# A change to a kernel

A Trainium2 kernel in raw Bass. Each change is traced through the code before it is run; then its result is given, and at the end why.

## The inputs

From the reference program:

~~~python
D_MODEL = 1024
BATCH = 1
SEQ = 512
DEPTH = 1
HEAD_DIM = 64
DIFF_HEADS = 4
DIFF_V_DIM = 2 * HEAD_DIM
DSA_HEADS = 4
DSA_LATENT = 128
DSA_V_DIM = 64
IDX_HEADS = 8
IDX_DIM = 32
DSA_TOPK_MAX = 256
MOBA_HEADS = 4
MOBA_BLOCK = 256
MOBA_TOPK_MAX = 3
N_BUCKETS = 32
MAX_DISTANCE = 128
N_BIAS_HEADS = DIFF_HEADS + DSA_HEADS + MOBA_HEADS
D_FF = 4 * D_MODEL
Q_BLOCK = 128
MOBA_Q_CHUNK = 32
EPS = 1e-6
A_Q = DIFF_HEADS * 2 * HEAD_DIM
A_K = DIFF_HEADS * 2 * HEAD_DIM
A_V = DIFF_HEADS * DIFF_V_DIM
B_Q = DSA_HEADS * DSA_LATENT
B_KV = DSA_LATENT
B_IQ = IDX_HEADS * IDX_DIM
B_IK = IDX_DIM
B_IW = IDX_HEADS
C_QKV = MOBA_HEADS * HEAD_DIM
G_COLS = 3 * D_MODEL
SPLIT_SIZES = (A_Q, A_K, A_V, B_Q, B_KV, B_IQ, B_IK, B_IW, C_QKV, C_QKV, C_QKV, G_COLS)
IN_COLS = A_Q + A_K + A_V + B_Q + B_KV + B_IQ + B_IK + B_IW + 3 * C_QKV + G_COLS
DEPTH_2 = 2
DEEPNORM_ALPHA = (2 * DEPTH_2) ** 0.25
DEEPNORM_BETA = (8 * DEPTH_2) ** -0.25
LN_EPS = 1e-5
CONV_CH = D_MODEL
def setup_inputs(seed=0):
    out = dict(first_inputs(seed))
    for name, value in second_inputs(seed + 1).items():
        if name != "x":
            out[name + "_2"] = value
    return out
def setup_inputs(seed=0):
    import zlib
    import numpy as np
    out = dict(_drawn_inputs(seed))
    spreads = {}
    factors = {'norm_mix': 4.771,
     'gate_b': 8.0,
     'diff_subln': 7.499,
     'dsa_kv_norm': 8.0,
     'norm_mlp': 3.163,
     'even_conv_b_2': 8.0,
     'even_conv_ln_g_2': 8.0,
     'even_conv_ln_b_2': 8.0,
     'even_ssm_conv_b_2': 8.0,
     'even_d_skip_2': 8.0,
     'even_ssm_norm_g_2': 8.0,
     'odd_head_norm_g_2': 8.0}
    for name, (base, spread) in spreads.items():
        noise = np.random.default_rng([zlib.crc32(name.encode()), seed]).standard_normal(out[name].shape)
        drawn = base * np.exp(spread * noise) if base else spread * noise
        out[name] = __import__('jax').numpy.asarray(drawn.astype(out[name].dtype))
    for name, factor in factors.items():
        out[name] = (out[name] * factor).astype(out[name].dtype)
    return out
~~~

## The kernel

This version passes the check below. Parts that the changes do not touch are left out, as marked.

~~~python
import math
from contextlib import ExitStack
import numpy as np
import concourse.bass as bass
from concourse import mybir
F32 = mybir.dt.float32
F32R = mybir.dt.float32r
ALU = mybir.AluOpType
ACT = mybir.ActivationFunctionType
AX = mybir.AxisListType
P = 128
D = 1024
# ... lines 13 to 26 left out
COL_AQ, COL_AK, COL_AV, COL_BQ = 0, 512, 1024, 1536
# ... lines 28 to 48 left out
RAW_SLOTS = 5
HIGH_SLOTS = 3
SPLIT_AHEAD = HIGH_SLOTS - 1
ARENA = 25728
HALF = S // 2
# ... lines 54 to 59 stand in the diff
    nf = np.maximum(n, 1).astype(np.float32)
    half = BUCKETS // 2
    large = half + (np.log(nf / np.float32(half)) / np.float32(math.log(128 / half)) * np.float32(half)).astype(np.int32)
    return np.where(n < half, n, np.minimum(large, BUCKETS - 1))
# ... lines 64 to 80 left out
class Progress:
    def __init__(self, sem, name, known):
        self.sem, self.name, self.known = sem, name, known
        self.count, self.marks = 0, {}
    def up(self, *mark, by=1):
        self.count += by
        if mark:
            self.marks[mark] = self.count
        return by
# ... lines 90 to 94 left out
    def wait_ge(self, progress, *mark):
        value = mark[0] if isinstance(mark[0], int) else progress.at(*mark)
        if value > self.seen.get(progress.name, 0):
            self.seen[progress.name] = value
            self.e.wait_ge(progress.sem, value)
class Ring:
    def __init__(self, name, bufs, rings, after=None):
        self.bufs, self.after, self.known = bufs, after, rings.known and rings.known[name]
        self.place, self.freed, self.n = {}, {}, 0
        self.holds, self.out, self.before = [None] * len(bufs), set(), {}
# ... lines 105 to 123 left out
        self.before[key] = progress.name, count
# ... lines 125 to 141 left out
    def of(self, *key):
        return self.bufs[0 if self.known is None else self.known["place"][key]]
    def free(self, progress, *key):
        self.freed[key] = progress.name, progress.count
# ... lines 146 to 154 left out
        self.split, self.first, self.final, self.pair, self.apart = split, first, final, pair, apart
# ... lines 156 to 168 left out
def plan(A):
    w_in, even, odd, e_out = A["w_in"][0], A["even_w_in_2"][0], A["odd_w_in_2"][0], A["even_w_out_2"][0]
    ada = [Unit("ada", m, [A["ada_w"][0][:, m * P:(m + 1) * P]], split=False) for m in range(48)]
    rest = iter(ada[16:ADA_LATE])
    plans = {"ada first": ada[:16]}
    project = (columns_of("av", w_in, COL_AV, 512, "X0", lead=True) + columns_of("aq", w_in, COL_AQ, 512, "X0")
# ... lines 175 to 190 left out
    fill = iter(columns_of("cq", w_in, COL_CQ, 256, "X0") + columns_of("ck", w_in, COL_CK, 256, "X0")
                + branch(0, A["w_br_a"][0], "ya"))
    for i in range(6):
        plans["index", i] = [next(fill), next(rest)]
    for i in range(17):
        plans["moba", i] = [u for u in (next(fill, None) if i % 4 or i in (8, 12) else None,) if u]
    fill = iter(branch(2, A["w_br_c"][0], "yc"))
    for i in range(17):
        plans["dsa", i] = [next(fill)] if i else []
        plans["dsa", i] += [next(rest)] if i % 4 < 2 else []
    assert not next(rest, None) and not next(fill, None)
    units = branch(1, A["w_br_b"][0], "yb")
    plans["b first"], plans["b second"], plans["b fill"] = units[:1], units[1:2], ada[ADA_LATE:ADA_LATE + 3]
    plans["branch b"] = []
    late = iter(ada[ADA_LATE + 3:])
    for u in units[2:]:
        plans["branch b"] += [u] + ([next(late)] if u.name == "branch" and u.m % KC < 5 else [])
    def before_norm(stage, units):
        plans[stage] = units[:-TAIL]
# ... lines 210 to 213 left out
    before_norm("w_o", columns_of("wo", A["w_o"][0], 0, D, "X1", lead=True))
    def mlp(stage, w1, w2, x):
        plans[stage, "ff1"] = after_norm((stage, "ff1"), columns_of(("ff1", stage), w1, 0, FF, x))
        parts = [(w2[i * D:(i + 1) * D, :], ("f", stage, i)) for i in range(4)]
        before_norm((stage, "ff2"), in_parts(("ff2", stage), parts, (range(4), range(4, KC - TAIL), range(KC - TAIL, KC))))
    mlp(0, A["w_ff1"][0], A["w_ff2"][0], "X2")
# ... lines 220 to 226 left out
    def memory(li):
        m = ("mem", li)
        return iter([Step(("memory", li), k) for k in range(0, KC, 2)]
                    + columns_of(("mv", li), A["xa_w_v_2"][li], 0, D, m, MEM)
                    + columns_of(("mk", li), A["xa_w_k_2"][li], 0, D, m, MEM))
    zs, kv = iter(columns_of("z", even, EV_Z, D, "X3")), memory(0)
    for c in range(NT):
        for q4 in range(5):
            plans["scan", c, q4] = [next(zs)] if q4 == 1 or (q4 == 3 and c < 2) else []
    plans["gated", 0] = list(zs)
    plans["gated", 1] = [next(kv) for _ in range(6)]
    plans["gated", 2] = [next(kv) for _ in range(2)]
    plans["y out"] = columns_of("yout", e_out[D:2 * D, :], 0, D, "y2", lead=True)
    for k in range(KC):
        plans["conv norm", k] = [next(kv) for _ in range(2 if k < 4 else 1)]
    assert not next(kv, None)
    before_norm((1, "out"), columns_of(("out", 1), e_out[0:D, :], 0, D, "X4", lead=True))
    def mixer_out(stage, units, kv):
        plans[stage, "out"] = []
        for n, u in enumerate(units):
            plans[stage, "out"].append(u)
            if n >= len(units) // 2 and not u.pair:
                plans[stage, "out"].append(next(kv))
        for k in range(KC):
            plans[stage, "norm", k] = [next(kv)]
        plans[stage, "kv"] = list(kv)
    def cross(stage, li, x):
        qs = columns_of(("xq", li), A["xa_w_q_2"][li], 0, D, x)
# ... lines 255 to 259 left out
        for i in range(17):
            plans[stage, "att", i] = [u for u in (next(left, None) if i % 2 == 0 or i >= 12 else None,) if u]
        before_norm((stage, "o"), columns_of(("xo", li), A["xa_w_o_2"][li], 0, D, ("o", li), lead=True))
    cross(1, 0, "X5")
    mlp(1, A["mlp_w1_2"][0], A["mlp_w2_2"][0], "X6")
    units = iter(after_norm("gla", columns_of("oq", odd, OD_Q, 512, "X7") + columns_of("ok", odd, OD_K, 512, "X7")))
    plans["gla low"] = [Unit("low", 0, [odd[:, OD_LOW:OD_LOW + GLA_RANK]], "X7")]
    for hd in range(4):
        plans["gla gate", hd] = [u for u in (next(units, None), next(units, None)) if u]
# ... lines 269 to 271 left out
    for t in range(NT):
        plans["gla att", t] = [next(gs)]
    for n in range(2 * NT):
        plans["gla scan", n] = [u for u in (next(gs, None),) if u]
    mixer_out(2, columns_of(("out", 2), A["odd_w_out_2"][0], 0, D, "X8", lead=True), memory(1))
    cross(2, 1, "X9")
    mlp(2, A["mlp_w1_2"][1], A["mlp_w2_2"][1], "X10")
    every = [u for stage in plans.values() for u in stage if isinstance(u, Unit)]
    for name, us in plans.items():
        if name[-1] == "lead":
            first = every.index(us[0])
# ... lines 283 to 288 stand in the diff
        if u.raw is None:
            u.raw, raws = raws % RAW_SLOTS, raws + 1
        if u.split and u.high is None:
            u.high, highs = highs % HIGH_SLOTS, highs + 1
        u.raw_before, raw_users[u.raw] = raw_users.get(u.raw), u
        if u.split:
            u.high_before, high_users[u.high] = high_users.get(u.high), u
# ... lines 296 to 301 stand in the diff
    with ctx:
        def sb(name, shape, dtype=F32):
            return ctx.enter_context(nc.sbuf_tensor(name, shape, dtype))
        progresses = {}
        def signal(name):
            known = None if schedule is None else schedule["marks"][name]
            progresses[name] = Progress(ctx.enter_context(nc.semaphore("s_" + name)), name, known)
# ... lines 309 to 315 stand in the diff
        d_pack = [signal(f"pack{n}") for n in range(5)]
        d_flip = [signal(f"flip{n}") for n in range(NT)]
        rings = Rings(progresses, schedule and schedule["rings"])
        plans, units, unit_of = plan(A)
# ... lines 320 to 327 left out
                    nc.alloc_sbuf_tensor_at(name + "_r", [P, words], F32R, offset=start))
        def area_of(a, off):
            return a[:, off:off + KC * WC]
        arena, arena_r = two_views("arena", ARENA)
# ... lines 332 to 337 stand in the diff
        wsmall = sb("wsmall", [P, KC, 16])
        stat = sb("stat", [P, 3, S])
        sq = sb("sq", [P, 2, S])
        eps_t = sb("eps", [P, 4])
# ... lines 342 to 351 left out
        flip = const[:, 3 * P + 2 * S:4 * P + 2 * S]
        banks = [ctx.enter_context(nc.psum_tensor(f"ps{i}", [P, 512], F32)) for i in range(8)]
        def area(off, *shape, r=False):
            n = int(np.prod(shape))
            assert off + n <= ARENA, (off, shape)
            v = (arena_r if r else arena)[:, off:off + n]
# ... lines 358 to 364 left out
        def flat(u, r):
            return raw_slots[u.raw][r][:, 0:u.kc * u.cols]
# ... lines 367 to 369 left out
        att = Ring("att", banks[4:8], rings)
# ... lines 371 to 374 left out
        before = None
        EVEN_SQ = ("conv", "g0", "g1")
        for st in ("mix", "n0", "r0", "r1", "conv", "g0", "g1") + tuple((i, j) for i in (1, 2) for j in range(3)):
# ... lines 378 to 383 left out
        packs, _ = area(o1, 6, P)
# ... lines 385 to 393 left out
        for n, names in enumerate(pack_lists):
# ... lines 395 to 398 left out
        conv_rows = A["even_conv_w_2"][0].rearrange("t (m p) -> (t m) p", p=P)
        def pack_rows(name):
            a = A[name]
# ... lines 402 to 404 left out
        def columns(name, m, k):
            n, at, _ = col[name]
# ... lines 407 to 431 left out
        bias, o = area(o, 12, S)
# ... lines 433 to 450 left out
        dl = lamb[:, P:P + 256]
        pr = lamb[:, 32:96]
        lam = lamb[:, 96:100]
# ... lines 454 to 473 left out
        XW_ = S + SSM_CONV - 1
# ... lines 475 to 482 left out
        raw, o = area(o, 3, XW_)
# ... lines 484 to 531 left out
        ot, _ = area(0, NT, D)
# ... lines 533 to 593 left out
        def sync_program(e):
            w = Once(e)
            e.dma_start(xin, A["x"][0].rearrange("(t p) n -> p t n", p=P)).then_inc(d_x.sem, d_x.up("x", by=16))
            w.wait_ge(pool, "packs zero")
            for name, _ in pack_lists[0]:
                n, at, rows = col[name]
                e.dma_start(packs[at:at + rows, n, :], pack_rows(name)).then_inc(d_pack[n].sem, d_pack[n].up("all", by=16))
            e.dma_start(lamb[0:BUCKETS, 0:12], A["rel_bias"]).then_inc(d_table.sem, d_table.up("table", by=16))
            e.dma_start(onehot, A["c_onehot"]).then_inc(d_onehot.sem, d_onehot.up("onehot", by=16))
            for u in units:
                if u.raw == RAW_SLOTS:
                    w.wait_ge(pe, "unit", u.room.n)
                if u.raw_before:
                    old = u.raw_before
                    if old.name == "ada" and of_ada(old) == "dve":
                        w.wait_ge(dve, "ada sum", old.m)
# ... lines 610 to 612 left out
                for d in u.dram:
                    dst = chunks(raw_slots[u.raw][0], u.kc, u.cols)[:, :, c:c + d.shape[1]]
                    e.dma_start(dst, d.rearrange("(k p) n -> p k n", p=P)).then_inc(
                        d_raw[u.raw].sem, d_raw[u.raw].up("unit", u.n, by=16))
                    c += d.shape[1]
            for t in range(NT):
                for half in range(2):
                    w.wait_ge(act if half else dve, "out", t, half)
                    e.dma_start(out[0, t * P:(t + 1) * P, half * 512:(half + 1) * 512],
                                ot[:, t, half * 512:(half + 1) * 512]).then_inc(d_out.sem, d_out.up("all", by=16))
            w.wait_ge(d_out, "all")
            w.wait_ge(d_strip, "strip")
        def tensor_program(e):
# ... lines 626 to 670 left out
            def lead_products(us, half, sums=None):
                hs = HALVES[half]
                outs = [(lin.of(*u.out) if half else bank_of(u))[:, hs] for u in us]
                for k in range(KC):
                    for u, b in zip(us, outs):
                        hi, lo = chunks(high_flat(u), u.kc, u.cols), chunks(flat(u, 1), u.kc, u.cols)
                        xh, _ = chunk_of(u, k)
# ... lines 678 to 684 left out
                for u, b in zip(us, outs):
                    hi = chunks(high_flat(u), u.kc, u.cols)
                    for k in range(KC):
                        _, xl = chunk_of(u, k)
# ... lines 689 to 715 left out
            def products(us):
                outs = [bank_of(u)[0:u.cols, 0:u.tokens] for u in us]
                for k in range(us[0].kc):
                    for u, b in zip(us, outs):
# ... lines 720 to 723 left out
                        e.matmul(b, hi[:, k, :], xh, start=u.first and k == 0, stop=False)
# ... lines 725 to 730 left out
            def ada_total(m):
                b, freed = att_now[0].take("ada", m)
                w.wait_ge(*freed)
                w.wait_ge(dve, "ada sum", m)
                two_parts(b[:, 0:1], m)
            def two_parts(b, m):
                e.matmul(b, ada_ring.of(m)[:, 0, :], ones[:, 0:1], start=True, stop=False)
                e.matmul(b, ada_ring.of(m)[:, 1, :], ones[:, 0:1], start=False, stop=True).then_inc(pe.sem, pe.up("ada", m))
                ada_ring.free(pe, m)
            def ada_column(u, b):
                wt = chunks(flat(u, 0), KC, P)
                w.wait_ge(d_raw[u.raw], "unit", u.n)
# ... lines 743 to 746 left out
            def ada_first(u, b):
                if u.m % 2 == 0:
                    return
                ada_column(u, b[:, u.m:u.m + 1])
                w.wait_ge(dve, "ada sum", u.m - 1)
                two_parts(b[:, u.m - 1:u.m], u.m - 1)
# ... lines 753 to 757 left out
            def memory_turn(li, k):
                b, freed = att_now[0].take("mem", li, k)
                w.wait_ge(*freed)
                w.wait_ge(d_mem[li], "mem")
                for kk in range(2):
                    for t in range(2):
                        last = e.transpose(b[:, kk * MEM + t * P:kk * MEM + (t + 1) * P],
# ... lines 765 to 771 stand in the diff
                        memory_turn(u.name[1], u.m)
                    elif u.name == "ada" and of_ada(u) == "pe":
                        ada_column(u, late_bank[0][:, u.m:u.m + 1])
                    elif u.name == "ada":
                        if u.m > 16:
                            ada_total(u.m - 1)
                    elif u.apart:
                        for half in range(2):
                            tail_products(u, half)
                    else:
                        group = [u, steps.pop(0)] if u.pair else [u]
                        products(group)
                        for v in group:
                            if v.name in TURNED:
                                flush()
                                turning.append(v)
# ... lines 788 to 828 left out
            def flip_over(h):
                b, freed = att.take("flip", h)
                w.wait_ge(*freed)
                w.wait_ge(d_flip[h % NT], "flip", h)
                e.matmul(b[:, :], flip, flips[h % NT], start=True, stop=True).then_inc(pe.sem, pe.up("flip", h))
# ... lines 834 to 847 stand in the diff
                w.wait_ge(*freed)
                for progress, *mark in marks:
                    w.wait_ge(progress, *mark)
                e.matmul(b[:, 0:(qt + 1) * P], q, k, start=True, stop=True).then_inc(pe.sem, pe.up("s", *key))
# ... lines 852 to 860 left out
            def weigh(key, b, v, first, final):
                w.wait_ge(act, "pt", *key, NT - 1)
                for kt in range(NT):
                    last = e.matmul(b[:, kt * P:S], v(kt), PT[:, kt, kt * P:S], start=first and kt == 0,
# ... lines 865 to 911 left out
            def block_out(h):
                if h % 2 == 0:
                    _, freed = att_out.take("o", "c", h // 2)
# ... lines 915 to 1191 left out
        def scalar_program(e):
# ... lines 1193 to 1196 left out
            def copy(o, i, *mark, scale=1.0):
                return e.activation(o, i, ACT.Copy, scale=scale).then_inc(act.sem, act.up(*mark))
            def round_ahead(n):
                while rounded[0] <= split_to[n]:
                    u = units[rounded[0]]
                    rounded[0] += 1
                    if u.split:
                        w.wait_ge(d_raw[u.raw], "unit", u.n)
                        if u.room:
                            w.wait_ge(pe, "unit", u.room.n)
                        if u.high_before:
                            w.wait_ge(pe, "unit", u.high_before.n)
                        e.activation(high_flat(u), flat(u, 0), ACT.Copy).then_inc(act.sem, act.up("high", u.n))
# ... lines 1210 to 1241 left out
            def rms(st, n, eps, o):
# ... lines 1243 to 1245 left out
                e.activation(o, b[:, :], ACT.Ln, bias=eps_t[:, eps:eps + 1], scale=1.0 / n).then_inc(act.sem, act.up())
# ... lines 1247 to 1255 left out
            def rstd_half(st, half):
                hs = HALVES[half]
                if st in BLOCK_NORMS:
# ... lines 1259 to 1265 left out
                    e.activation(o, o, ACT.Ln, bias=eps_t[:, 1:2]).then_inc(act.sem, act.up())
                else:
                    o = stat[:, 0, hs]
                    w.wait_ge(pe, "q", st, half)
                    e.activation(o, att4.of("q", st, half)[:, 0:HALF], ACT.Ln, bias=eps_t[:, 0:1], scale=1.0 / D).then_inc(
# ... lines 1271 to 1300 left out
            def layer_rstd(st):
                w.wait_ge(dve, "var", st)
                e.activation(rstd, rstd, ACT.Ln, bias=eps_t[:, 1:2]).then_inc(act.sem, act.up())
                w.wait_ge(act, act.count)
                e.activation(rstd, rstd, ACT.Exp, scale=-0.5).then_inc(act.sem, act.up("rstd", st))
            def evacuate(u):
# ... lines 1307 to 1326 left out
                elif name == "gate":
# ... lines 1328 to 1331 left out
                    e.activation(g, b, ACT.Tanh, bias=gbh[:, m:m + 1], scale=0.5).then_inc(act.sem, act.up("tanh", m))
# ... lines 1333 to 1350 left out
                elif name == "xbc":
# ... lines 1352 to 1355 left out
                    copy(r[:, SSM_CONV - 1:], b, "raw", m)
# ... lines 1357 to 1370 left out
            def xbc_half(m):
                b = lin.of("xbc", m)
                w.wait_ge(dve, "short conv", m)
                e.activation(xbc[:, m, :], b[:, :], ACT.Identity, bias=hb12[:, m:m + 1], scale=0.5).then_inc(
# ... lines 1375 to 1377 left out
                e.activation(s, b[:, :], ACT.Tanh, bias=hb12[:, m:m + 1], scale=0.5).then_inc(
# ... lines 1379 to 1389 left out
            def run_steps(steps):
                steps = list(steps)
                while steps:
                    u = steps.pop(0)
                    if isinstance(u, Step):
                        if u.name != "ada end":
                            memory_part(u.name[1], u.m)
                        continue
                    round_ahead(u.n)
                    evacuate(u)
                    if u.pair:
                        evacuate(steps.pop(0))
            def run(stage):
                run_steps(plans[stage])
            e.dma_start(const[:, :], A["c_square"]).then_inc(d_const.sem, d_const.up("const", by=16))
            w.wait_ge(pool, "packs zero")
            for n in (1, 2):
                for name, _ in pack_lists[n]:
                    _, at, rows = col[name]
                    e.dma_start(packs[at:at + rows, n, :], pack_rows(name)).then_inc(d_pack[n].sem, d_pack[n].up("all", by=16))
            e.dma_start(packs[:, 3, :], conv_rows[0:P, :]).then_inc(d_pack[3].sem, d_pack[3].up("all", by=16))
            e.dma_start(packs[0:CONV_W * KC - P, 4, :], conv_rows[P:CONV_W * KC, :]).then_inc(
                d_pack[4].sem, d_pack[4].up("all", by=16))
            w.wait_ge(dve, "vec", 0)
            e.activation(cond[:, :, 0], columns("c", 0, KC), ACT.Tanh, scale=0.5).then_inc(act.sem, act.up("cond tanh"))
            for k in range(KC):
                w.wait_ge(pe, "hx", k)
                copy(hT[:, k, :], att.of("hx", k)[:, :], "hx", k)
                att.free(act, "hx", k)
            for k in range(KC):
                square("mix", k, hT[:, k, :], act, "hx", k)
            rms("mix", D, 0, stat[:, 0, :])
            for c0, c1 in STRIP_PARTS:
                w.wait_ge(pe, "strip", c0)
# ... lines 1424 to 1442 stand in the diff
                    act.sem, act.up("xh", "X0", k))
# ... lines 1444 to 1450 stand in the diff
                e.activation(row, row, ACT.Exp, bias=st[:, 0:1], accum_out=st[:, 1:2]).then_inc(act.sem, act.up("exp", *key))
            def rows_turned(key, qt, *before):
                w.wait_ge(pe, "t", *key)
                if before:
                    w.wait_ge(pe, *before)
                copy(PT[:, 0:qt + 1, qt * P:(qt + 1) * P],
                     att_now[0].of("t", *key)[:, 0:(qt + 1) * P].rearrange("p (a b) -> p a b", b=P), "pt", *key)
                att_now[0].free(act, "t", *key)
            for i in range(17):
# ... lines 1460 to 1479 left out
                if i == 14:
                    w.wait_ge(pe, "kv turn")
                    copy(kv, att.of("kv turn")[:, :].rearrange("p (a b) -> p a b", b=P), "kv")
# ... lines 1483 to 1503 left out
            def weights_of(key, qt):
# ... lines 1505 to 1507 left out
                copy(row, row, "attn", *key, scale=st[:, 2:3])
# ... lines 1509 to 1535 left out
            run("b first")
# ... lines 1537 to 1546 left out
            def modulated_high(k, half):
                hs = HALVES[half]
                w.wait_ge(dve, "scaled", 1, k, half)
                e.activation(XH[:, k, hs], mlp_in[:, k, hs], ACT.Identity, bias=shift(1, k), scale=1.0).then_inc(
# ... lines 1551 to 1575 left out
            def conv_out(*slot):
                for m in conv_ends[slot]:
                    w.wait_ge(dve, "conv", m)
                    e.activation(conv[:, m, :], conv_bank[m % 2][:, :], ACT.Identity, bias=column("even_conv_b_2", m)).then_inc(
# ... lines 1580 to 1584 left out
                    e.activation(s, conv_bank[m % 2][:, :], ACT.Square, bias=column("even_conv_b_2", m)).then_inc(
# ... lines 1586 to 1602 left out
            def scan_begin(c, q4):
# ... lines 1604 to 1616 left out
                for j in range(4):
                    hd = c * 16 + q4 * 4 + j
                    e.activation(DEC[:, j, :], DEC[:, j, :], ACT.Exp, bias=nacs[:, hd:hd + 1]).then_inc(
# ... lines 1620 to 1652 left out
            steps = list(plans["y out"])
            while steps:
# ... lines 1655 to 1658 left out
                steps = steps[take:]
# ... lines 1660 to 1662 left out
            def conv_silu(k):
                w.wait_ge(dve, "norm", "conv", k)
                e.activation(conv[:, k, :], conv[:, k, :], ACT.Identity, bias=column("even_conv_ln_b_2", k)).then_inc(
# ... lines 1666 to 1682 left out
            def layer_high(st):
                def high(k, half):
                    hs = HALVES[half]
                    w.wait_ge(dve, "norm", st, k, half)
                    e.activation(XH[:, k, hs], hT[:, k, hs], ACT.Identity, bias=ln_b(st, k), scale=1.0).then_inc(
                        act.sem, high_done(NORMED[st], k, half))
                return high
            def layer_biases(st):
                def biases(n):
                    for k in ((0, 1, 2), (3, 4, 5), (6, 7))[n]:
                        w.wait_ge(dve, "xl", NORMED[st], k)
                        e.activation(hT[:, k, :], hT[:, k, :], ACT.Identity, bias=ln_b(st, k)).then_inc(
                            act.sem, act.up("hb", st, k))
                return biases
            def last_bias(k, half):
                hs = HALVES[half]
                w.wait_ge(dve, "norm", (2, 2), k, half)
                e.activation(hT[:, k, hs], hT[:, k, hs], ACT.Identity, bias=ln_b((2, 2), k)).then_inc(
                    act.sem, act.up("hb", (2, 2), k, half))
            def cross_attention(stage):
                li = stage - 1
                def cross_begin(hd, qt):
# ... lines 1705 to 1709 left out
                    e.activation(row, b[:, 0:MEM], ACT.Exp, bias=st[:, 1:2], scale=256 ** -0.5, accum_out=st[:, 2:3]).then_inc(
                        act.sem, act.up("xexp", li, hd, qt))
                    att4.free(act, "x", li, hd, qt)
                def cross_end(hd, qt):
                    if qt == 0:
                        _, freed = pt_ring[li].take(hd)
# ... lines 1716 to 1780 left out
            for hd in range(GLA_HEADS):
                w.wait_ge(pe, "gla q", hd)
                e.activation(KE[:, hd, :], att4.of("gla q", hd)[:, :], ACT.Ln, bias=eps_t[:, 1:2], scale=1.0 / 256).then_inc(
# ... lines 1784 to 1792 left out
            def mixer_high(k):
                w.wait_ge(dve, "norm", (2, 0), k)
                e.activation(XH[:, k, :], hT[:, k, :], ACT.Identity, bias=ln_b((2, 0), k), scale=1.0).then_inc(
# ... lines 1796 to 1812 left out
        def vector_program(e):
# ... lines 1814 to 1817 left out
            def lower_ahead(n):
                while lowered[0] <= split_to[n]:
                    u = units[lowered[0]]
                    lowered[0] += 1
                    if u.split and u.low == "dve":
                        w.wait_ge(d_raw[u.raw], "unit", u.n)
# ... lines 1824 to 1950 left out
            def evacuate(u):
# ... lines 1952 to 1988 left out
                elif name == "xbc":
                    tap = lambda j: column("even_ssm_conv_w_2", j * XBC_C + m)
                    r, more = raw_ring.of(m), list(slot_taps["xbc", m])
                    w.wait_ge(act, "raw", m)
# ... lines 1993 to 2018 left out
            def ada_sum(u):
# ... lines 2020 to 2022 left out
                w.wait_ge(d_raw[u.raw], "unit", u.n)
# ... lines 2024 to 2026 left out
                for k in range(2, KC):
                    w.wait_ge(dve, dve.count - 1)
                    e.scalar_tensor_tensor(out=a[:, k % 2, :], in0=wt[:, k, :], scalar=cond[:, k, :], in1=a[:, k % 2, :],
                                           op0=ALU.mult, op1=ALU.add).then_inc(dve.sem, dve.up("ada sum", u.m))
            def ada_total(m):
                b = att_now[0].of("ada", m)
                w.wait_ge(pe, "ada", m)
                e.tensor_tensor(modc[:, m:m + 1], b[:, 0:1], column("ada_b", m), ALU.add).then_inc(dve.sem, dve.up("mod", m))
                att_now[0].free(dve, "ada", m)
            def ada_late():
                m, n = ADA_LATE, 48 - ADA_LATE
                w.wait_ge(pe, *unit_mark("ada", 47))
# ... lines 2039 to 2049 left out
            def run_steps(steps):
                steps = list(steps)
                while steps:
                    u = steps.pop(0)
                    if isinstance(u, Step):
                        memory_part(u.name[1], u.m)
                        continue
                    lower_ahead(u.n)
                    if u.name == "ada" and of_ada(u) == "pe":
                        continue
                    if u.name == "ada":
                        if u.m > 16:
                            ada_total(u.m - 1)
                        ada_sum(u)
                    else:
                        evacuate(u)
                        if u.pair:
                            evacuate(steps.pop(0))
            def run(stage):
                run_steps(plans[stage])
# ... lines 2070 to 2088 left out
            def ada_first(u):
                lower_ahead(u.n)
                if u.m % 2 == 0:
                    ada_sum(u)
            for u in plans["ada first"]:
                ada_first(u)
            w.wait_ge(pe, "ada", 14)
            w.wait_ge(pe, *unit_mark("ada", 15))
# ... lines 2097 to 2103 stand in the diff
                e.scalar_tensor_tensor(out=s, in0=s, scalar=1.0, in1=columns(name, 0, 8), op0=ALU.add, op1=ALU.mult).then_inc(
                    dve.sem, dve.up("gain", i))
            gains(0, "norm_mix")
            def scaled(k):
# ... lines 2108 to 2121 left out
            w.wait_ge(d_lam, "lam")
            for j in range(2):
                w.wait_ge(dve, dve.count)
                e.tensor_tensor(pr, dl[:, j * 128:j * 128 + 64], dl[:, j * 128 + 64:j * 128 + 128], ALU.mult).then_inc(
                    dve.sem, dve.up())
                w.wait_ge(dve, dve.count)
                e.tensor_reduce(lam[:, j:j + 1], pr, AX.X, ALU.add).then_inc(dve.sem, dve.up("lam sums"))
            w.wait_ge(act, "lam exp")
            e.tensor_tensor(lam[:, 2:3], lam[:, 1:2], lam[:, 0:1], ALU.subtract).then_inc(dve.sem, dve.up())
            w.wait_ge(dve, dve.count)
            e.tensor_scalar(lam[:, 2:3], lam[:, 2:3], -LAM_INIT, None, ALU.add).then_inc(dve.sem, dve.up("lam"))
# ... lines 2133 to 2138 stand in the diff
                row, freed = ring.take(*key)
                st, st_freed = st_ring.take(*key)
                row = row[:, 0:n]
                w.wait_ge(*freed)
                w.wait_ge(*st_freed)
                w.wait_ge(pe, "s", *key)
                e.scalar_tensor_tensor(out=row, in0=b[:, 0:n], scalar=scale, in1=bias[:, hb, S - n:S],
# ... lines 2146 to 2156 left out
            def diff_end(h, qt):
# ... lines 2158 to 2164 left out
                e.tensor_tensor(s1[:, 3:4], s1[:, 2:3], lam[:, 2:3], ALU.mult).then_inc(dve.sem, dve.up())
# ... lines 2166 to 2368 left out
            e.tensor_tensor(v4(dt_), lin.of("dt")[:, 0:64].rearrange("p (c h) -> p c h", c=NT),
                            prm[:, 0, :].unsqueeze(1).to_broadcast([P, NT, 16]), ALU.add).then_inc(dve.sem, dve.up())
# ... lines 2371 to 2376 left out
            e.tensor_tensor(v4(adt), v4(dt_), prm[:, 1, :].unsqueeze(1).to_broadcast([P, NT, 16]), ALU.mult).then_inc(
# ... lines 2378 to 2394 left out
            def scan_begin(c, q4):
                E1, DEC, _ = (sets[q4 % 2][:, j, :, :] for j in range(3))
# ... lines 2397 to 2402 left out
                e.tensor_tensor(DEC, bb, seg_mask.unsqueeze(1).to_broadcast([P, 4, P]), ALU.add).then_inc(
# ... lines 2404 to 2409 left out
                e.tensor_tensor(DEC, DEC, CB[:, g, :].unsqueeze(1).to_broadcast([P, 4, P]), ALU.mult).then_inc(
# ... lines 2411 to 2422 left out
            for c in range(NT):
# ... lines 2424 to 2426 left out
                for half in range(2):
# ... lines 2428 to 2430 left out
                    for par in range(2):
                        e.tensor_tensor(pair(XP)[:, half * 4:half * 4 + 4, par, par * DH:(par + 1) * DH], bb[:, :, par, :],
                                        dtc[:, half * 4:half * 4 + 4, par].unsqueeze(2).to_broadcast([P, 4, DH]), ALU.mult).then_inc(
# ... lines 2434 to 2446 left out
                for g in range(2):
# ... lines 2448 to 2450 left out
                    for par in range(2):
                        s = pair(ST)[:, g * 4:(g + 1) * 4, par, par * DH:(par + 1) * DH]
                        e.tensor_tensor(s, s, de[:, g * 4:(g + 1) * 4, par].unsqueeze(2).to_broadcast([P, 4, DH]), ALU.mult).then_inc(
# ... lines 2454 to 2485 left out
            steps = list(plans["y out"])
            while steps:
# ... lines 2488 to 2491 left out
                steps = steps[take:]
# ... lines 2493 to 2690 left out
        def gpsimd_program(e):
            w = Once(e)
            lowered = [0]
            def lower_ahead(n):
                while lowered[0] <= split_to[n]:
                    u = units[lowered[0]]
                    lowered[0] += 1
                    if u.split and u.low == "pool":
                        w.wait_ge(d_raw[u.raw], "unit", u.n)
# ... lines 2700 to 2743 left out
            def run_steps(steps):
                steps = list(steps)
                while steps:
                    u = steps.pop(0)
                    if isinstance(u, Step):
                        continue
                    lower_ahead(u.n)
                    evacuate(u)
                    if u.pair:
                        evacuate(steps.pop(0))
# ... lines 2754 to 2759 stand in the diff
            for h in range(12):
                if h >= NT:
                    w.wait_ge(pe, "flip", h - NT)
                e.dma_start(flips[h % NT], bass.AP(A["strip"].tensor, h * 640, [[1, P], [1, S]])).then_inc(
# ... lines 2764 to 2771 stand in the diff
            w.wait_ge(dve, "xl", "X0", KC - 1)
            e.memset(wuv, 0.0).then_inc(pool.sem, pool.up("wuv zero"))
            w.wait_ge(pool, "wuv zero")
            for h in range(4):
                e.dma_start(wuv[:, h, (h % 2) * DH:(h % 2) * DH + DH], A["dsa_w_uv"][0, h]).then_inc(
                    d_wuv.sem, d_wuv.up("all", by=16))
# ... lines 2778 to 2785 left out
            run("b first")
# ... lines 2787 to 2791 left out
            for j, name in enumerate(("even_dt_bias_2", "even_a_log_2", "even_d_skip_2")):
                e.dma_start(prm[:, j, :], A[name].to_broadcast([P, 16])).then_inc(d_prm.sem, d_prm.up("all", by=16))
            w_even = A["even_w_in_2"][0]
            e.dma_start(wsmall[:, :, :], w_even[:, EV_DT:EV_DT + 16].rearrange("(k p) n -> p k n", p=P)).then_inc(
                d_wdt.sem, d_wdt.up("wdt", by=16))
# ... lines 2797 to 2802 left out
            e.memset(raw[:, :, 0:SSM_CONV - 1], 0.0).then_inc(pool.sem, pool.up())
# ... lines 2804 to 2809 left out
            for i, u in enumerate(plans["ev gv"]):
                run_steps([u])
                conv_inputs("gv", i)
            for u in plans["ev xbc"]:
                run_steps([u])
                conv_inputs("xbc", u.m)
            for c in range(NT):
# ... lines 2817 to 2823 left out
                for par in range(2 if c < NT - 1 else 0):
                    e.tensor_tensor(pair(XW)[:, :, par, :], pair(XP)[:, :, par, par * DH:(par + 1) * DH],
                                    dtec[:, :, par].unsqueeze(2).to_broadcast([P, 8, DH]), ALU.mult).then_inc(
                        pool.sem, pool.up("xw", c))
                for q4 in range(5):
                    if q4 < 4:
                        E1, _, CE = (sets[q4 % 2][:, j, :, :] for j in range(3))
# ... lines 2831 to 2834 left out
                        e.tensor_tensor(CE, E1, xbc[:, 10 + q4 // 2, cs].unsqueeze(1).to_broadcast([P, 4, P]), ALU.mult).then_inc(
# ... lines 2836 to 2838 left out
            def load_memory(li):
                e.dma_start(mem, A["mem_2"][0].rearrange("(t p) n -> p t n", p=P)).then_inc(d_mem[li].sem, d_mem[li].up("mem", by=16))
# ... lines 2841 to 2865 left out
            e.dma_start(wg2[0:GLA_RANK, :], A["odd_w_gate2_2"][0]).then_inc(d_wg2.sem, d_wg2.up("wg2", by=16))
# ... lines 2867 to 2898 left out
        with nc.Block() as block:
            @block.sync
            def _(e):
                sync_program(e)
            @block.scalar
            def _(e):
                scalar_program(e)
            @block.vector
            def _(e):
                vector_program(e)
            @block.gpsimd
            def _(e):
                gpsimd_program(e)
            @block.tensor
            def _(e):
# ... lines 2914 to 2922 left out
def kernel(**inputs):
# ... lines 2924 to 2928 left out
    def described(schedule):
        nc = bacc.Bacc("TRN2", target_bir_lowering=False, num_devices=1)
        A = {key[3:]: nc.dram_tensor(key, a.shape, mybir.dt.from_np(a.dtype), kind="ExternalInput").ap()
             for key, a in arrays.items()}
        A["strip"] = nc.dram_tensor("strip", (12, 640), F32, kind="Internal").ap()
        out = nc.dram_tensor("out", (1, S, D), F32, kind="ExternalOutput").ap()
        return nc, program(nc, A, out, schedule)
    nc, _ = described(described(None)[1])
    r = run_bass_kernel_spmd(nc, [arrays], core_ids=[0])
    return r.results[0]["out"]
~~~

## The check

Each version is built for the chip and then run in the instruction-level simulator with its race detector on. The run must end, and the outputs must be finite and agree with the reference within bounds. A version can fail by a data race, a semaphore race, a deadlock, NaN or inf, wrong values, a read of memory that it has not written, or a refusal by the build. The simulator fills memory that was never written with NaN and refuses most reads of bytes that still belong to an earlier tile. The race detector takes semaphore waits and drains, with what follows from them, as order. Queue order serves between TensorE's matmuls and transposes, except in the row-tile case below; on another engine it does not order a compute instruction's write after an earlier compute instruction's read, whatever the distance. It also counts as data races, when nothing orders them, two engines on one PSUM bank and 32-partition quadrant, reads included; two matmuls from different row tiles of one tiling mode into one bank and quadrant; and two Pool instructions in which different Q7 cores both read or both write the same 16 partitions, the cores being counted from each operand's start partition. A wait on an engine's compute instruction covers its earlier compute instructions. Most reads of SBUF or PSUM bytes last written under another tensor's name are refused, padding included.

## Change 1, to the kernel above

~~~diff
--- before.py
+++ after.py
@@ -54,6 +54,7 @@
 HALVES = (slice(0, HALF), slice(HALF, S))
 TAIL = LEAD = 3
 O_LEAD = 8192
+ADA_PLACES = tuple(4864 + 1024 * j for j in range(7)) + tuple(14848 + 1024 * j for j in range(6))
 ADA_LATE = 40
 def t5_bucket(n):
     n = np.maximum(n, 0)
@@ -283,6 +284,8 @@
             for j, u in enumerate(us):
                 u.high, u.room = HIGH_SLOTS + j, every[first - TAIL - 1]
             us[-1].raw = RAW_SLOTS
+    for j, u in enumerate(plans["ada first"][:len(ADA_PLACES)]):
+        u.raw = RAW_SLOTS + 1 + j
     raw_users, high_users, raws, highs = {}, {}, 0, 0
     for n, u in enumerate(every):
         u.n = n
@@ -296,6 +299,7 @@
     by_name = {(u.name, u.m): u for u in every}
     for u in every[by_name["cv", 0].n:by_name["gate", KC].n] + every[by_name["evv", 1].n:by_name["yout", KC - 1].n + 1]:
         u.low = "pool"
+    plans["project parts"] = [project[:2]] + [[u] for u in project[2:]]
     return plans, every, by_name
 def program(nc, A, out, schedule):
     ctx = ExitStack()
@@ -309,7 +313,7 @@
             return progresses[name]
         pe, act, dve, pool = (signal(n) for n in ("pe", "act", "dve", "pool"))
         low_by = {"dve": dve, "pool": pool}
-        d_raw = [signal(f"raw{i}") for i in range(RAW_SLOTS + 1)]
+        d_raw = [signal(f"raw{i}") for i in range(RAW_SLOTS + 1 + len(ADA_PLACES))]
         d_const, d_x, d_table, d_onehot, d_strip, d_lam, d_prm, d_wdt, d_wuv, d_wg2, d_out = (
             signal(n) for n in ("const", "x", "table", "onehot", "strip", "lam", "prm", "wdt", "wuv", "wg2", "out"))
         d_mem = [signal(f"mem{li}") for li in range(2)]
@@ -332,6 +336,7 @@
         raw_slots = [two_views(f"w{i}", KC * WC) for i in range(RAW_SLOTS)]
         high_slots += [area_of(arena_r, O_LEAD + j * KC * WC) for j in range(LEAD)]
         raw_slots.append([area_of(a, O_LEAD + LEAD * KC * WC) for a in (arena, arena_r)])
+        raw_slots += [[area_of(a, o) for a in (arena, arena_r)] for o in ADA_PLACES]
         const = sb("const", [P, 4 * P + 2 * S])
         ones = sb("ones", [P, P])
         vec = sb("vec", [P, 6, P])
@@ -765,7 +770,9 @@
                                            mem[:, t, (k + kk) * P:(k + kk + 1) * P], ident)
                 last.then_inc(pe.sem, pe.up("mem", li, k))
             def run(stage):
-                steps = list(plans[stage])
+                run_units(plans[stage])
+            def run_units(steps):
+                steps = list(steps)
                 while steps:
                     u = steps.pop(0)
                     if isinstance(u, Step):
@@ -834,14 +841,14 @@
             first = iter(plans["ada first"])
             ada_bank, freed = lin.take("ada first")
             w.wait_ge(*freed)
-            for h in range(12):
-                for _ in range(4 if h == 0 else 1):
-                    ada_first(next(first), ada_bank)
-                if h:
-                    flip_over(h - 1)
-            flip_over(11)
-            ada_first(next(first), ada_bank)
-            run("project")
+            for u in first:
+                ada_first(u, ada_bank)
+            for h in range(4):
+                flip_over(h)
+            for i, part in enumerate(plans["project parts"]):
+                run_units(part)
+                if i < 8:
+                    flip_over(4 + i)
             flush()
             def scores(key, q, k, qt, *marks):
                 b, freed = att_now[0].take("s", *key)
@@ -1424,19 +1431,14 @@
                 w.wait_ge(pe, "pack", 4)
                 copy(strip[:, c0:c1], att.of("strip", c0)[0:12, 0:c1 - c0], "strip", c0)
                 att.free(act, "strip", c0)
-            for h in range(12):
-                if h == 0:
-                    for n in range(4):
-                        round_ahead(plans["ada first"][n].n)
-                else:
-                    round_ahead(plans["ada first"][3 + h].n)
-                    w.wait_ge(pe, "flip", h - 1)
-                    copy(bias[:, h - 1, :], att.of("flip", h - 1)[:, :], "flip", h - 1)
-                    att.free(act, "flip", h - 1)
-            w.wait_ge(pe, "flip", 11)
-            copy(bias[:, 11, :], att.of("flip", 11)[:, :], "flip", 11)
-            att.free(act, "flip", 11)
-            round_ahead(plans["ada first"][15].n)
+            def flip_out(h):
+                w.wait_ge(pe, "flip", h)
+                copy(bias[:, h, :], att.of("flip", h)[:, :], "flip", h)
+                att.free(act, "flip", h)
+            for u in plans["ada first"]:
+                round_ahead(u.n)
+            for h in range(4):
+                flip_out(h)
             for k in range(KC):
                 w.wait_ge(dve, "scaled", 0, k)
                 e.activation(XH[:, k, :], sq_rings["n0"].of(k), ACT.Identity, bias=shift(0, k), scale=1.0).then_inc(
@@ -1444,7 +1446,10 @@
             w.wait_ge(dve, "lam sums")
             e.activation(lam[:, 0:2], lam[:, 0:2], ACT.Exp).then_inc(act.sem, act.up("lam exp"))
             w.wait_ge(d_strip, "strip")
-            run("project")
+            for i, part in enumerate(plans["project parts"]):
+                run_steps(part)
+                if i < 8:
+                    flip_out(4 + i)
             flush()
             def exponential(key, row, st):
                 w.wait_ge(dve, "max", *key)
@@ -2097,7 +2102,6 @@
             e.tensor_tensor(modc[:, 0:16], lin.of("ada first")[:, 0:16], columns("ada_b", 0, 16), ALU.add).then_inc(
                 dve.sem, dve.up("mod", 15))
             lin.free(dve, "ada first")
-            w.wait_ge(act, "flip", 11)
             def gains(i, name):
                 s = modc[:, 24 * i + 8:24 * i + 16]
                 w.wait_ge(dve, "mod", 39 if i else 15)
@@ -2133,6 +2137,7 @@
             e.tensor_scalar(sub_g, column("diff_subln"), 1.0 - LAM_INIT, None, ALU.mult).then_inc(dve.sem, dve.up("sub g"))
             e.tensor_scalar(gbh[:, :], columns("gate_b", 0, 24), 0.5, None, ALU.mult).then_inc(dve.sem, dve.up("gbh"))
             run("project")
+            w.wait_ge(act, "flip", 11)
             def rows_begin(ring, key, qt, scale, hb, extra=None):
                 n = (qt + 1) * P
                 b = att_now[0].of("s", *key)
@@ -2754,6 +2759,8 @@
             def run(stage):
                 run_steps(plans[stage])
             e.memset(packs, 0.0).then_inc(pool.sem, pool.up("packs zero"))
+            e.dma_start(dl, A["diff_lambda"].rearrange("a b c -> a (b c)").to_broadcast([P, 256])).then_inc(
+                d_lam.sem, d_lam.up("lam", by=16))
             w.wait_ge(act, "strip", STRIP_PARTS[1][0])
             e.dma_start(A["strip"], strip).then_inc(d_strip.sem, d_strip.up("strip", by=16))
             w.wait_ge(d_strip, "strip")
@@ -2764,8 +2771,6 @@
                     d_flip[h % NT].sem, d_flip[h % NT].up("flip", h, by=16))
             for u in plans["ada first"]:
                 lower_ahead(u.n)
-            e.dma_start(dl, A["diff_lambda"].rearrange("a b c -> a (b c)").to_broadcast([P, 256])).then_inc(
-                d_lam.sem, d_lam.up("lam", by=16))
             run("project")
             w.wait_ge(pe, "flip", 11)
             e.memset(cv, 0.0).then_inc(pool.sem, pool.up("cv zero"))
~~~

### Trace

1. The diff, in order.
   - `ADA_PLACES`: arena offsets 4864 to 11008 (seven) and 14848 to 19968 (six), step 1024.
   - `plan`: the first 13 units of "ada first" get raw slots 6 to 18.
   - `plan`: `plans["project parts"]` is added at the end.
   - `d_raw`: grows from 6 to 19 semaphores.
   - `raw_slots`: gains 13 pairs of arena views.
   - PE: `run_units` is split out; flips 0 to 3 follow all the ada work and flips 4 to 11 follow project parts 0 to 7.
   - ScalarE: `flip_out` follows the same order.
   - VectorE: the wait on `"flip", 11` moves from before `gains` to after `run("project")`.
   - Pool: the `dl` load moves ahead of the strip store.

2. Slot numbers. `raw_slots` has `w0` to `w4` (0 to 4), the lead slot at index 5, then indexes 6 to 18. `u.raw = RAW_SLOTS + 1 + j` gives 6 to 18 for j = 0 to 12. `d_raw` has 5 + 1 + 13 = 19 entries. Units 13, 14 and 15 keep `u.raw is None`, so they take ring slots 0, 1 and 2, and following units that need the ring take 3, 4, 0. The counts agree.

3. Bounds. The places cover 4864 to 12032 and 14848 to 20992, below `ARENA = 25728`. The second span is 6144 words, which equals `bias` at 12 * 512. The hole from 12032 to 14848 is 2816 words. The arena offsets of `xin`, `packs`, `flips` and `bias` are in left-out lines, so the fit is suggested by the sizes, not proved.

4. Does the sync queue overwrite anything by loading these places with no wait? `u.raw_before` is None for each of the 13, so the loads go out at once. They race only if an early occupant (such as `xin`, `packs`, `onehot`, `strip` or `flips`) lies inside the two spans. No printed line puts one there, and the hole looks chosen to avoid some of them.

5. If `bias` lies on the second span, can a flip copy overwrite an ada weight still being read? PE runs `for u in first: ada_first(u, ada_bank)` before `flip_over(0)`. An odd m is read by PE itself; an even m is read by `ada_sum` on VectorE, and PE has `w.wait_ge(dve, "ada sum", u.m - 1)` for m = 1, 3, ..., 15, reaching sum 14. `flip_out(0)` waits for `pe "flip" 0`. The chain through PE covers all readers. Project outputs written after a project product inherit the same order.

6. Tensor names. The DMA writes `raw_slots[u.raw][0]`, the F32 arena view, and `ada_column` reads `flat(u, 0)`, the same view. These units have `split=False`, so no rounding reads through the other name. When the lead slots later use 8192 to 12288, the lead unit waits for `u.room` and its data is written anew.

7. `project parts`. `every` is built from `plans` before the new key is added, so units are not duplicated. Each part runs through `while steps`, and `if u.pair` pops a partner. Part 0 holds two units, which fits a leading pair from `lead=True`. A pair further on would pop an empty list; `columns_of` is left out, and only its first call printed has `lead=True`. There are at least av 4 + aq 4 = 8 units, and the expression at `project = (` continues beyond them, so eight parts for `i < 8` is easily met with any further family of columns. The loops on PE and ScalarE use the same list.

8. Is there a cycle through flips? Pool's h = 4 load waits for `pe "flip" 0`, and its h = 11 load for flip 7, which PE issues after part 3. PE parts 0 to 3 reach av 0 to 3 and aq 0. The pool lowering begins at `by_name["cv", 0]`, so these units have their low parts from elsewhere. Pool cannot read PSUM, as the Trainium skill states, so it cannot itself empty the linear banks. What else Pool's `evacuate` does for av or aq is left out.

9. Why must `dl` move? VectorE waits `d_lam "lam"` before `project`, and ScalarE waits for `"lam sums"` before its own parts. At the old place, `dl` would follow flip 11's load, which needs PE flip 7, which needs evacuated project products. That would be a cycle. The new place, just after the `packs` memset, breaks it. `dl` is `lamb[:, 128:384]`; `pr` is 32:96, `lam` is 96:100, and the early `rel_bias` load takes columns 0:12. None overlap.

10. Ring `att`, banks 4 to 7. PE takes flips 0 to 3, then product, flip 4, product, flip 5. ScalarE frees in the same order: `run_steps(part)`, then `flip_out(4 + i)`. For i = 0, flip 4 follows part 0 on both sides; for i = 7, flip 11 follows part 7. Any flushed turns interleave alike where ScalarE empties them. No inversion appears in the printed lines.

11. ScalarE now rounds up to `split_to` of unit 15 before any flip copy. If this reaches unit 18, its load into slot 0 waits for ada 13's read on PE. PE reaches that before any flip and needs no flip copy for it. This closes.

12. The removed VectorE wait. `act "flip" 11` also covered earlier ScalarE work: `hT` copies and `rms("mix", ...)` into `stat`. Does `scaled(k)` still wait for the norm? The body of `scaled` is left out, so an own wait there can be neither confirmed nor denied. For the `bias` itself, `rows_begin` reads it after the moved wait, with flip 11 copied after part 7. That reader is ordered.

13. Project outputs now overlap in time with flip buffers. If av or aq outputs shared the `flips` bytes, ScalarE or VectorE would write under a DMA. Pool keeps `w.wait_ge(pe, "flip", 11)` before `memset(cv, 0.0)`, which suggests it is `cv` that needs this order. The addresses of av and aq are left out.

14. Weighing. No printed line shows a fault. A data race through step 12 or 13 is the main alternative, with a cycle through step 8 behind it. The riskiest new access is the set of ada weights in arena bytes that `bias` and project outputs may reuse; PE's `w.wait_ge(dve, "ada sum", u.m - 1)`, followed by flips issued after the whole ada loop, closes it. The matching move of `dl` shows that the cycle was broken. The forecast is a pass.

Verdict before the run: it passes the check (chance of passing: 66 in 100).

### Result

The version passed the check. It also gave the right result on a Trainium2 chip.

## Why change 1 passed

A near version deadlocked:

~~~text
DeadlockException: Deadlock detected!
simulate(): machine quiescent with 41 timeline(s) still parked — deadlock:
  core 0 I-105: parked on SemWait { wait: SyncWait { sync_type: semaphore, id: 100, ant_name: Some("s_pe"), wait_mode: sem_ge_imm, wait_value: Some(41), wait_reg: None }, receive_overhead_ns: 0 }
  core 0 I-10665: parked on SemWait { wait: SyncWait { sync_type: semaphore, id: 101, ant_name: Some("s_act"), wait_mode: sem_ge_imm, wait_value: Some(38), wait_reg: None }, receive_overhead_ns: 29 }
~~~

From that version to this one:

~~~diff
--- before.py
+++ after.py
@@ -2760,4 +2760,6 @@
                 run_steps(plans[stage])
             e.memset(packs, 0.0).then_inc(pool.sem, pool.up("packs zero"))
+            e.dma_start(dl, A["diff_lambda"].rearrange("a b c -> a (b c)").to_broadcast([P, 256])).then_inc(
+                d_lam.sem, d_lam.up("lam", by=16))
             w.wait_ge(act, "strip", STRIP_PARTS[1][0])
             e.dma_start(A["strip"], strip).then_inc(d_strip.sem, d_strip.up("strip", by=16))
@@ -2770,6 +2772,4 @@
             for u in plans["ada first"]:
                 lower_ahead(u.n)
-            e.dma_start(dl, A["diff_lambda"].rearrange("a b c -> a (b c)").to_broadcast([P, 256])).then_inc(
-                d_lam.sem, d_lam.up("lam", by=16))
             run("project")
             w.wait_ge(pe, "flip", 11)
~~~

The easiest place to break was Pool's queue. Flip load `h` waits for `pe, "flip", h - NT`, and PE now issues `flip_over(4)` to `flip_over(11)` after project parts 0 to 7. Pool's last load, h = 11, therefore needs flip 7, which follows part 3.

VectorE waits `d_lam, "lam"` before `run("project")`. ScalarE waits `dve, "lam sums"` before its parts, where it rounds weights further and evacuates results. With `dl` loaded after the flip loop, Pool waited for project progress, which waited for VectorE and ScalarE, which waited for Pool. The `dl` load placed right after the `packs` memset cuts this ring. In the earlier kernel PE issued all twelve flips before `run("project")`, and ScalarE copied them before its `"lam sums"` wait, so the late load was harmless.

The near version differs only in that placement and stopped with 41 timelines parked. I-105 waits for `s_pe` at 41 and I-10665 for `s_act` at 38. The message does not name their engines or marks; the first is likely behind the missing PE progress, the second behind ScalarE stopped at `"lam sums"`. The rule is from the code: a load that others need may not queue behind waits that those others can meet only after they have the load.

The trace in hindsight. The forecast was right. Step 9 decided it: it found the ring through flip 7, `"lam sums"` and `d_lam`, and the near version's deadlock bears it out. No step's conclusion is proved false, but step 7's "only its first call printed has `lead=True`" holds for the `project` expression alone: later printed calls of `columns_of`, such as the one for "wo", have it too. Which resource stops PE within parts 0 to 3 is in left-out lines, so "needs evacuated project products" is a likely link.

Steps 3, 4, 8, 12 and 13 rested on left-out addresses or bodies. The pass settles for the simulator that no race arises from the 13 unguarded ada loads, from moving the `act "flip" 11` wait, or from project outputs beside the flips.

To carry over. When work on one engine is spread between later stages, list every queue that waits on it and check whether anything those stages need, even an unrelated small DMA, stands behind that wait.
